# A change to a kernel

A Trainium2 kernel in Tile for eight cores. Each change is traced through the code before it is run; then its result is given, and at the end why.

## The inputs

From the reference program:

~~~python
D_MODEL = 1024
BATCH = 1
SEQ = 512
DEPTH = 1
CHUNK = 64
EPS = 1e-6
NEG_INF = -1e30
CONV_CH = 512
CONV_K = 31
N_Q_HEADS = 8
N_KV_HEADS = 2
HEAD_DIM = 64
Q_GROUP = N_Q_HEADS // N_KV_HEADS
ATTN_WIDTH = N_Q_HEADS * HEAD_DIM
KV_WIDTH = N_KV_HEADS * HEAD_DIM
WINDOW = 128
WINDOW_CHUNKS = WINDOW // CHUNK
BAND = WINDOW_CHUNKS * CHUNK
N_BRANCH = 2
OFF_CONV = 0
OFF_Q = OFF_CONV + 2 * CONV_CH
OFF_K = OFF_Q + ATTN_WIDTH
OFF_V = OFF_K + KV_WIDTH
OFF_GATE = OFF_V + KV_WIDTH
IN_COLS = OFF_GATE + N_BRANCH * D_MODEL
PEER_HEADS = 8
PEER_NKEYS = 128
PEER_N = PEER_NKEYS * PEER_NKEYS
PEER_QDIM = 256
PEER_HALF = PEER_QDIM // 2
PEER_TOPK = 16
PEER_BLOCK = 128
N_MOD = 6
kernel_name = "hybrid_conv_swa_peer_block"
_drawn_inputs = setup_float32
def setup_float32(seed: int = 0) -> dict:
    key = jax.random.key(0)
    ks = jax.random.split(key, 24)
    f32 = jnp.float32
    nrm = lambda k, shape, sc: jax.random.normal(k, shape, f32) * sc
    return {
        "x": nrm(ks[0], (BATCH, SEQ, D_MODEL), 1.0),
        "c": nrm(ks[1], (BATCH, D_MODEL), 1.0),
        "w_ada": nrm(ks[2], (DEPTH, D_MODEL, N_MOD * D_MODEL), D_MODEL ** -0.5),
        "b_ada": nrm(ks[3], (DEPTH, N_MOD * D_MODEL), 0.02),
        "g_norm1": 1.0 + nrm(ks[4], (DEPTH, D_MODEL), 0.02),
        "w_in": nrm(ks[5], (DEPTH, D_MODEL, IN_COLS), D_MODEL ** -0.5),
        "w_dw": nrm(ks[6], (DEPTH, CONV_K, CONV_CH), CONV_K ** -0.5),
        "b_dw": nrm(ks[7], (DEPTH, CONV_CH), 0.02),
        "ln_g": 1.0 + nrm(ks[8], (DEPTH, CONV_CH), 0.02),
        "ln_b": nrm(ks[9], (DEPTH, CONV_CH), 0.02),
        "w_conv_out": nrm(ks[10], (DEPTH, CONV_CH, D_MODEL), CONV_CH ** -0.5),
        "w_attn_out": nrm(ks[11], (DEPTH, ATTN_WIDTH, D_MODEL), ATTN_WIDTH ** -0.5),
        "attn_sinks": nrm(ks[12], (DEPTH, N_Q_HEADS), 0.5),
        "w_out": nrm(ks[13], (DEPTH, D_MODEL, D_MODEL), D_MODEL ** -0.5),
        "g_norm2": 1.0 + nrm(ks[14], (DEPTH, D_MODEL), 0.02),
        "w_pq": nrm(ks[15], (DEPTH, D_MODEL, PEER_HEADS * PEER_QDIM), D_MODEL ** -0.5),
        "sub_keys": nrm(ks[16], (DEPTH, PEER_HEADS, 2, PEER_NKEYS, PEER_HALF), PEER_HALF ** -0.5),
        "peer_u": nrm(ks[17], (DEPTH, PEER_N, D_MODEL), D_MODEL ** -0.5),
        "peer_v": nrm(ks[18], (DEPTH, PEER_N, D_MODEL), PEER_TOPK ** -0.5),
        "g_final": 1.0 + nrm(ks[19], (D_MODEL,), 0.02),
    }
def setup_float32(seed=0):
    import zlib
    import numpy as np
    out = dict(_drawn_inputs(seed))
    spreads = {}
    factors = {'b_ada': 2.745,
     'g_norm1': 5.462,
     'b_dw': 6.081,
     'ln_g': 27.589,
     'ln_b': 27.118,
     'attn_sinks': 8.0,
     'g_norm2': 16.569,
     'g_final': 7.839}
    for name, (base, spread) in spreads.items():
        noise = np.random.default_rng([zlib.crc32(name.encode()), seed]).standard_normal(out[name].shape)
        drawn = base * np.exp(spread * noise) if base else spread * noise
        out[name] = jnp.asarray(drawn.astype(out[name].dtype))
    for name, factor in factors.items():
        out[name] = (out[name] * factor).astype(out[name].dtype)
    return out
def setup_inputs():
    return {k: jnp.asarray(v).astype(jnp.bfloat16) for k, v in setup_float32(0).items()}
~~~

## The kernel

This version passes the check below. Parts that the changes do not touch are left out, as marked.

~~~python
import numpy as np
import concourse.bass as bass
from concourse import mybir
BF = mybir.dt.bfloat16
F32 = mybir.dt.float32
I32 = mybir.dt.int32
ALU = mybir.AluOpType
ACT = mybir.ActivationFunctionType
AX = mybir.AxisListType
GROUPS = [list(range(8))]
CORES = ("core_a", "core_b", "hbm")
EPS = 1e-6
def input_shard_spec():
    return {
        "w_ada": (None, None, CORES),
        "b_ada": (None, CORES),
        "w_dw": (None, None, CORES),
        "b_dw": (None, CORES),
        "attn_sinks": (None, CORES),
        "w_pq": (None, None, CORES),
        "peer_u": (None, CORES, None),
        "peer_v": (None, CORES, None),
    }
def _core_table():
    q = np.arange(64)[:, None]
    j = np.arange(128)[None, :]
    dist = np.abs(q + 64 - j).astype(np.float32)
    out = np.zeros((8, 128, 258), np.float32)
    for h in range(8):
        b = -(2.0 ** (-(h + 1))) * dist
        first = b.copy()
        first[:, :64] = -1e30
        out[h, :64, 0:128], out[h, 64:, 0:128] = first, b
        out[h, :64, 128:256], out[h, 64:, 128:256] = b, b
        out[h, :, 256 + h % 2] = 1.0
    return out
def kernel(tc, ins, outs):
    nc = tc.nc
    pid = nc.partition_id()
    V, S, T, P, SY = nc.vector, nc.scalar, nc.tensor, nc.gpsimd, nc.sync
    table = nc.inline_tensor(_core_table(), name="core_table")
    from contextlib import ExitStack
    with ExitStack() as st:
        sb = st.enter_context(tc.sbuf_pool(name="sb", bufs=1))
        ps = st.enter_context(tc.psum_pool(name="ps", bufs=1))
        cur = [sb]
        def tl(shape, dt, name, tag=None, bufs=None, pool=None):
            kw = {}
            if tag:
                kw["tag"] = tag
            if bufs:
                kw["bufs"] = bufs
            return (pool or cur[0]).tile(shape, dt, name=name, **kw)
        def mmt(name, shape=(128, 512), dt=F32):
            return ps.tile(list(shape), dt, name=name, tag="mm", bufs=3)
        def hht(name, shape=(128, 512), dt=F32):
            return ps.tile(list(shape), dt, name=name, tag="hh", bufs=2)
        def trt(name, shape=(128, 1024), dt=BF):
            return ps.tile(list(shape), dt, name=name, tag="tr", bufs=2)
        def smt(name, shape, dt=F32):
            return ps.tile(list(shape), dt, name=name, tag="sm", bufs=1)
        def bc(ap, shape):
            return ap.broadcast_to(shape)
        def rsqrt(name, xx, shape, steps=2, fill=lambda: None):
            yy = tl(shape, I32, name + "_y", tag="rq_y" + str(shape[1]))
            V.tensor_scalar(yy[:], xx.bitcast(I32), -0.5, float(0x5F3759DF), ALU.mult, ALU.add)
            yf = yy[:].bitcast(F32)
            uu = tl(shape, F32, name + "_u", tag="rq_u" + str(shape[1]))
            for _ in range(steps):
                fill()
                V.scalar_tensor_tensor(uu[:], yf, -0.5, yf, ALU.mult, ALU.mult)
                fill()
                V.tensor_tensor(uu[:], uu[:], xx, ALU.mult)
                fill()
                V.scalar_tensor_tensor(yf, uu[:], 1.5, yf, ALU.add, ALU.mult)
            return yf
        def rsqrt_act(name, xx, shape):
            yy = tl(shape, F32, name + "_y", tag="ra_y" + str(shape[1]))
            S.activation(yy[:], xx, ACT.Ln)
            S.activation(yy[:], yy[:], ACT.Exp, scale=-0.5)
            return yy[:]
        def after(inst, *befores):
            for b in befores:
                tc.add_manual_dep(inst.ins, b.ins.name,
                                  mybir.DependencyInfo(mybir.DependencyClass.Sync, mybir.DependencyReason.DATA),
                                  reason="load order")
            return inst
        bulk = []
        def load(out, in_, depth=4):
            d = SY.dma_start(out=out, in_=in_)
            if len(bulk) >= depth:
                after(d, bulk[-depth])
            bulk.append(d)
            return d
        def exchange(dst, src, pat, kind):
            with tc.collective(replica_groups=GROUPS, shared_outs=[dst], sems=1) as cc:
                inc = cc.remote_dma_broadcast_einops(dst, src, remote_sem=cc.sems[0], **{kind: pat})
                return cc.wait_inc(cc.sems[0], inc, acquire=[dst])
        def alltoall(dst, src):
            exchange(dst, src, "R p S f -> S p R f", "rearrange")
        def allgather(dst, src):
            return exchange(dst, src, "R p f -> S p R f", "repeat")
        wco = tl([128, 2, 4, 1024], BF, "wco", tag="L0")
        wout = tl([128, 8, 1024], BF, "wout", tag="L1")
        ust = [tl([128, 8, 1024], BF, "ust%d" % i, tag="L%d" % (2 + i)) for i in range(2)]
        wpq = tl([128, 8, 256], BF, "wpq")
        uT = tl([128, 8, 2048], BF, "uT")
        n2a = tl([128, 8, 8, 64], BF, "n2a")
        vec = tl([128, 38], F32, "vec")
        lnv = tl([128, 9], F32, "lnv")
        mod = tl([128, 8, 6], F32, "mod")
        G2 = tl([128, 8], F32, "G2")
        ga1h = tl([128, 8], F32, "ga1h")
        xoT = tl([128, 8, 64], F32, "xoT")
        kT16 = tl([128, 16, 128], BF, "kT16")
        ryy = tl([128, 8, 64], BF, "ryy")
        ryo = tl([128, 8, 64], BF, "ryo")
        rg = tl([128, 8, 128], BF, "rg")
        tab = tl([128, 258], F32, "tab")
        iota8 = tl([128, 128, 8], BF, "iota8")
        ident = tl([128, 128], BF, "ident")
# ... lines 122 to 124 left out
        ones1 = tl([1, 128], BF, "ones1")
# ... lines 126 to 128 left out
        SEG = [(0, 1, 16), (1, 1, 8), (2, 2, 5), (4, 4, 3), (8, 8, 1)]
        NS = sum(n * m for _, n, m in SEG)
# ... lines 131 to 133 left out
        manual = st.enter_context(ExitStack())
        ET = mybir.EngineType
        manual.enter_context(tc.manual_schedule(engines={ET.PE, ET.Activation, ET.DVE, ET.SP}))
# ... lines 137 to 146 left out
        rows2 = tl([16, 128], BF, "rows2")
        V.memset(rows2[:], 0.0)
        bz = tl([128, 5], F32, "bz")
        bzh = tl([128, 5], F32, "bzh")
# ... lines 151 to 158 left out
        id2 = tl([128, 64], BF, "id2")
# ... lines 160 to 167 left out
        up = tl([128, 544], BF, "up")
        P.memset(up[:], 0.0)
        rows = tl([38, 128], BF, "rows")
        S.dma_start(out=rows[0:8], in_=ins["c"][0].rearrange("(k p) -> k p", p=128))
        S.dma_start(out=rows[8:14], in_=ins["b_ada"][0].rearrange("(k p) -> k p", p=128))
        S.dma_start(out=rows[14:22], in_=ins["g_norm1"][0].rearrange("(k p) -> k p", p=128))
        S.dma_start(out=rows[22:30], in_=ins["g_norm2"][0].rearrange("(k p) -> k p", p=128))
        S.dma_start(out=rows[30:38], in_=ins["g_final"].rearrange("(k p) -> k p", p=128))
# ... lines 176 to 179 left out
        x = tl([128, 4, 1024], BF, "x", tag="e1")
# ... lines 181 to 183 left out
        win = tl([128, 8, 576], BF, "win", tag="e2")
        W = ins["w_in"][0].rearrange("(k p) n -> p k n", p=128)
# ... lines 186 to 191 left out
        SY.dma_start(out=tab[:], in_=table[bass.ds(pid, 1)].rearrange("o p j -> (o p) j"))
        SY.dma_start(out=rows2[0:15], in_=ins["w_dw"][0][0:30].rearrange("(i two) c -> i (two c)", two=2))
        SY.dma_start(out=rows2[15:16, 0:64], in_=ins["w_dw"][0][30:31])
        rows3 = tl([9, 128], BF, "rows3")
        SY.dma_start(out=rows3[0:4], in_=ins["ln_g"][0].rearrange("(k p) -> k p", p=128))
        SY.dma_start(out=rows3[4:8], in_=ins["ln_b"][0].rearrange("(k p) -> k p", p=128))
# ... lines 198 to 200 left out
        SY.dma_start(out=sink[:], in_=ins["attn_sinks"][:, :].broadcast_to([128, 1]))
        tp = trt("tp_rows", (128, 64))
        T.transpose(tp[:, 0:38], rows[:], ident[0:38, 0:38])
        V.tensor_copy(vec[:], tp[:, 0:38])
        cT, bada, g1v, g2v, gfv = vec[:, 0:8], vec[:, 8:14], vec[:, 14:22], vec[:, 22:30], vec[:, 30:38]
# ... lines 206 to 213 left out
        mps = smt("mod_ps", (128, 6, 2))
# ... lines 215 to 220 left out
        mod_in = allgather(mod[:], modo[:])
        wcr = [ins[n][0].rearrange("(r p) n -> p r n", p=128) for n in ("w_conv_out", "w_attn_out")]
        ur = ins["peer_u"][0].rearrange("(i p) d -> p i d", p=128)
# ... lines 224 to 226 left out
        xo = tl([64, 1024], BF, "xo")
        keys = tl([128, 16, 128], BF, "keys", tag="keys")
        for a in (1, 0):
            for i in range(4):
                d = load(wco[:, a, i], wcr[a][:, i])
                if len(bulk) == 1:
                    after(d, mod_in)
        load(xo[:], ins["x"][0][bass.ds(pid * 64, 64), :])
        for i in range(8):
            load(ust[0][:, i], ur[:, i])
# ... lines 237 to 254 left out
        sh1, sc1, ga1, sh2, sc2, ga2 = [mv[:, 8 * i:8 * i + 8] for i in range(6)]
        G1 = tl([128, 8], F32, "G1")
        V.scalar_tensor_tensor(G1[:], sc1, 1.0, g1v, ALU.add, ALU.mult)
        wg = tl([128, 8, 576], BF, "wg", tag="e0")
# ... lines 259 to 263 left out
        ms = tl([128, 4], F32, "ms")
        V.tensor_scalar(ms[:], ssq[:], 1.0 / 1024, EPS, ALU.mult, ALU.add)
        def wlo_step():
            k = wlo_step.k
            if k < 8:
                V.scalar_tensor_tensor(wlo[:, k], win[:, k, 0:128], G1[:, k:k + 1], wg[:, k, 0:128], ALU.mult, ALU.subtract)
            wlo_step.k += 1
# ... lines 271 to 281 left out
        S1 = tl([128, 8, 2], BF, "S1")
        V.tensor_copy(S1[:, :, 0], sh1)
        V.tensor_tensor(S1[:, :, 1], sh1, S1[:, :, 0], ALU.subtract)
        MB = [(0, 128), (128, 128), (256, 128), (384, 128), (512, 64)]
        bps = {}
        def zmm(m, extra=None, z=None):
            o0, n = MB[m]
            z = z or mmt("z%d" % m)
            for k in range(8):
                T.matmul(z[:n], wg[:, k, o0:o0 + n], xT[:, k, :], start=(k == 0), stop=(k == 7 and extra is None))
            if extra is not None:
                for k in range(8):
                    T.matmul(z[:n], extra[:, k], xT[:, k, :], start=False, stop=(k == 7))
            b = bps[m] = smt("bz%d" % m, (128, 2))
            for k in range(8):
                T.matmul(b[:n], win[:, k, o0:o0 + n], S1[:, k, :], start=(k == 0), stop=(k == 7))
            return z
        def zbias(m):
            n, b = MB[m][1], bps[m]
            V.tensor_copy(bz[:n, m:m + 1], b[:n, 0:1])
            V.tensor_tensor(bz[:n, m:m + 1], bz[:n, m:m + 1], b[:n, 1:2], ALU.add)
            V.tensor_scalar(bzh[:n, m:m + 1], bz[:n, m:m + 1], 0.5, None, ALU.mult)
# ... lines 304 to 317 left out
        for k in range(8):
            S.activation(wg[:, k, 256:384], win[:, k, 256:384], ACT.Copy, scale=G1[:, k:k + 1])
# ... lines 320 to 325 left out
        zbias(1)
        zt = tl([128, 512], F32, "zt", tag="b2")
        V.tensor_tensor(zt[:], zc[:], rb[:], ALU.mult)
        zb = tl([64, 512], BF, "zb")
        S.activation(zb[:], zt[64:128], ACT.Tanh, bias=bzh[64:128, 1:2], scale=0.5)
# ... lines 331 to 335 left out
        bias = tab[:, 0:256].rearrange("p (v j) -> p v j", v=2)
# ... lines 337 to 348 left out
        tp2 = trt("tp_rows2", (128, 64))
        T.transpose(tp2[:, 0:16], rows2[:], ident[0:16, 0:16])
        wd = tl([128, 16], F32, "wd")
        V.tensor_scalar(wd[:], tp2[:, 0:16], 0.5, None, ALU.mult)
# ... lines 353 to 355 left out
        par = [tab[:, 256:257], tab[:, 257:258]]
        idp = tl([128, 2, 64], BF, "idp")
        bdw = tl([128, 1], F32, "bdw")
        for a in range(2):
            V.tensor_scalar(idp[:, a], id2[:], par[a], None, ALU.mult)
        dwm = tl([128, 16, 128], BF, "dwm")
        for i in range(16):
            V.tensor_scalar(dwm[:, i], idp[:].rearrange("p a c -> p (a c)"), wd[:, i:i + 1], None, ALU.mult)
        for a in range(2):
            V.tensor_scalar(bdw[64 * a:64 * a + 64], lnv[64 * a:64 * a + 64, 8:9], par[a][64 * a:64 * a + 64], None, ALU.mult)
        yp = hht("yp")
        for i in range(16):
            T.matmul(yp[:], dwm[:, i, :], up[:, 2 * i:2 * i + 512], start=(i == 0), stop=(i == 15))
# ... lines 369 to 378 left out
        tpv = trt("tpv", (128, 8, 64))
# ... lines 380 to 384 left out
        sy = tl([128, 8, 64], BF, "sy")
        S.activation(sy[:].rearrange("p s t -> p (s t)"), yp[:], ACT.Identity, bias=bdw[:])
        alltoall(ryy[:], sy[:])
# ... lines 388 to 399 left out
        sg = tl([128, 8, 2, 64], BF, "sg")
        def gate(g):
            zbias(2 + g)
            gt = misc[:, 1 + g]
            V.tensor_tensor(gt, zg[g][:], rb[:], ALU.mult)
            S.activation(gt, gt, ACT.Tanh, bias=bzh[:, 2 + g:3 + g], scale=0.5)
            V.tensor_scalar(sg[:, :, g, :], gt.rearrange("p (s t) -> p s t", s=8), 1.0, None, ALU.add)
        zg[1] = zmm(3)
        gate(0)
        gate(1)
        alltoall(rg[:], sg[:].rearrange("p s g t -> p s (g t)"))
        def ut(n=1, eng="s"):
            for _ in range(n):
                i = ut.i
                ut.i += 1
                tpu = hht("tpu", (128, 1024), BF)
                for k in range(8):
                    T.transpose(tpu[:, k * 128:(k + 1) * 128], ust[i // 8][:, i % 8, k * 128:(k + 1) * 128], ident[:])
                (S.copy if eng == "s" else V.tensor_copy)(uT[:, :, i * 128:(i + 1) * 128], tpu[:].rearrange("p (k e) -> p k e", k=8))
        ut.i = 0
        V.scalar_tensor_tensor(G2[:], sc2, 1.0, g2v, ALU.add, ALU.mult)
        V.tensor_scalar(ga1h[:], ga1, 0.5, None, ALU.mult)
        tpo = trt("tpo", (128, 512))
        for k in range(8):
            T.transpose(tpo[:, k * 64:(k + 1) * 64], xo[:, k * 128:(k + 1) * 128], ident[0:64, 0:64])
        V.tensor_copy(xoT[:], tpo[:].rearrange("p (k c) -> p k c", k=8))
        def meansq(name, src, on, n, w=64):
            p = smt(name, (128, w))
            for r in range(n):
                T.matmul(p[:], on[:], src[:, r], start=(r == 0), stop=False)
            T.matmul(p[:], eps1[:], ones1[:, 0:w], start=False, stop=True)
            return p
        ut(2)
# ... lines 433 to 441 left out
        o4 = tl([128, 4, 64], BF, "o4")
# ... lines 443 to 448 left out
        lt = tl([128, 4, 64], F32, "lt")
        sy2 = tl([128, 4, 64], BF, "sy2")
# ... lines 451 to 454 left out
        for i in range(2):
# ... lines 456 to 460 left out
        S.activation(lt[:], d[:], ACT.Tanh, scale=0.5)
        warm = tl([1, 128], F32, "warm")
        S.activation(warm[:], ones1[:], ACT.Ln)
        V.scalar_tensor_tensor(sy2[:], lt[:], 1.0, d[:], ALU.add, ALU.mult)
        early.__exit__(None, None, None)
        cur[0] = st.enter_context(tc.sbuf_pool(name="late", bufs=1, reuse_waits="tile"))
        rg4 = rg[:].rearrange("p (g r) (m t) -> p g (r m) t", g=2, m=2)
        t2 = tl([128, 8, 64], F32, "t2")
# ... lines 469 to 478 left out
        mop = mmt("mop", (128, 8, 64))
# ... lines 480 to 484 left out
        V.tensor_tensor(h[:], mop[:], bc(ga1h[:].unsqueeze(2), [128, 8, 64]), ALU.mult)
        V.tensor_tensor(h[:], h[:], xoT[:], ALU.add)
        hsq = tl([128, 8, 64], BF, "hsq")
        S.activation(hsq[:], h[:], ACT.Square)
        hsp = meansq("hsp", hsq, on1024, 8)
        hn = tl([128, 8, 64], F32, "hn")
        V.tensor_tensor(hn[:], h[:], bc(G2[:].unsqueeze(2), [128, 8, 64]), ALU.mult)
        hr = rsqrt_act("hr", hsp[:], [128, 64])
# ... lines 493 to 496 left out
        for i in range(11):
            ut(1, "sv"[i % 2])
        manual.close()
        qs = tl([128, 8, 2, 64], BF, "qs")
        for c in range(2):
# ... lines 502 to 507 left out
        key = tl([128, 8, 128], I32, "key")
# ... lines 509 to 530 left out
        idx = tl([128, 8, 16, 16], BF, "idx", tag="fa", bufs=2)
# ... lines 532 to 551 left out
        S.activation(eb[:], eb[:], ACT.Exp)
# ... lines 553 to 570 left out
        tpq = trt("tpq", (128, 3, 64))
# ... lines 572 to 577 left out
        gel = tl([128, 16, 512], BF, "gel", tag="L2", pool=sb)
        for i in range(16):
            hp = hht("hp")
            for k in range(8):
                T.matmul(hp[:], uT[:, k, i * 128:(i + 1) * 128], n2a[:, :, k, :], start=(k == 0), stop=(k == 7))
            S.activation(gel[:, i], hp[:], ACT.Gelu)
        arxb = tl([128, 2, 8, 16, 32], BF, "arxb", tag="L3", pool=sb)
        for hf in range(2):
            asnd = tl([128, 8, 16, 32], BF, "asnd", bufs=2)
            asv = asnd[:].rearrange("p s i t -> p (s i) t")
            for g in range(4):
                t0 = hf * 32 + g * 8
                oj = tl([128, 128, 8], BF, "oj", bufs=2)
                oi = tl([128, 128, 8], BF, "oi", bufs=2)
                def pbc(q):
                    return bc(pkT[:, q, t0:t0 + 8].unsqueeze(1), [128, 128, 8])
                V.tensor_tensor(oi[:], iota8[:], pbc(0), ALU.is_equal)
                V.tensor_tensor(oj[:], iota8[:], pbc(1), ALU.is_equal)
                V.tensor_tensor(oi[:], oi[:], pbc(2), ALU.mult)
                for q4 in range(2):
# ... lines 598 to 602 left out
        gel5 = gel[:].rearrange("p i (r f t) -> p f i r t", r=8, f=2)
        h2 = tl([128, 8, 64], F32, "h2")
        fsq = tl([128, 8, 64], BF, "fsq")
        outr = outs[0][0].rearrange("(r f t) d -> f t r d", r=8, f=2)
        def project(hf, q):
            tk = slice(32 * hf, 32 * hf + 32)
            osnd = tl([128, 8, 4, 32], BF, "osnd", bufs=2)
            orx = tl([128, 8, 4, 32], BF, "orx", bufs=2)
            for dd in range(4):
                db = q * 4 + dd
                opp = mmt("opp", (128, 8, 32))
                for i in range(16):
                    T.matmul(opp[:], vs[i // 8][:, i % 8, db * 128:(db + 1) * 128], gel5[:, hf, i], start=(i == 0), stop=(i == 15))
                S.copy(osnd[:, :, dd, :], opp[:])
            alltoall(orx[:].rearrange("p r d t -> p r (d t)"), osnd[:].rearrange("p s d t -> p s (d t)"))
            osp = smt("osp", (128, 4, 32))
            for r in range(8):
                T.matmul(osp[:], ident[:], orx[:, r], start=(r == 0), stop=(r == 7))
            dbs = slice(q * 4, q * 4 + 4)
            V.tensor_tensor(h2[:, dbs, tk], osp[:], bc(ga2[:, dbs].unsqueeze(2), [128, 4, 32]), ALU.mult)
            V.tensor_tensor(h2[:, dbs, tk], h2[:, dbs, tk], h[:, dbs, tk], ALU.add)
            S.activation(fsq[:, dbs, tk], h2[:, dbs, tk], ACT.Square)
        def finish(hf):
            tk = slice(32 * hf, 32 * hf + 32)
            fsp = meansq("fsp", fsq[:, :, tk], on1024, 8, 32)
            fo = tl([128, 8, 32], F32, "fo", bufs=2)
            V.tensor_tensor(fo[:], h2[:, :, tk], bc(gfv.unsqueeze(2), [128, 8, 32]), ALU.mult)
            fr = rsqrt_act("fr%d" % hf, fsp[:], [128, 32])
            fb = tl([128, 8, 32], BF, "fb", bufs=2)
            V.tensor_tensor(fb[:], fo[:], bc(fr.unsqueeze(1), [128, 8, 32]), ALU.mult)
            tpf = trt("tpf", (128, 2, 128))
            for k in range(8):
                a = 32 * (k // 2)
                T.transpose(tpf[a:a + 32, k % 2], fb[:, k], ident[:])
            fs = tl([128, 256], BF, "fs", bufs=2)
            V.tensor_copy(fs[:], tpf[:].rearrange("p a b -> p (a b)"))
            fa = tl([128, 8, 256], BF, "fa", tag="fa", bufs=2)
            allgather(fa[:], fs[:])
            for a in range(4):
                (SY if a % 2 else S).dma_start(out=outr[hf][:, :, a * 256:(a + 1) * 256], in_=fa[a * 32:a * 32 + 32])
        for hf in range(2):
            for i in range(16):
                g4 = gel5[:, hf, i]
                V.tensor_tensor(g4, g4, arxb[:, hf, :, i, :], ALU.mult)
        project(0, 0)
        project(0, 1)
        project(1, 0)
        finish(0)
        project(1, 1)
        finish(1)
~~~

## The check

Each version is built for the chip and then run in the instruction-level simulator with its race detector on. The run must end, and the outputs must be finite and agree with the reference within bounds. A version can fail by a data race, a semaphore race, a deadlock, NaN or inf, wrong values, a read of memory that it has not written, or a refusal by the build. The simulator fills memory that was never written with NaN and refuses most reads of bytes that still belong to an earlier tile. Tile gives a tile its slot at its first write; tiles of one tag take their slots in the order in which the code first writes them, while other ready work may be reordered; a deadlock over slots is found when the kernel is built.

## Change 1, to the kernel above

~~~diff
--- before.py
+++ after.py
@@ -25,20 +25,26 @@
     q = np.arange(64)[:, None]
     j = np.arange(128)[None, :]
     dist = np.abs(q + 64 - j).astype(np.float32)
-    out = np.zeros((8, 128, 258), np.float32)
+    out = np.zeros((8, 128, 256), np.float32)
     for h in range(8):
         b = -(2.0 ** (-(h + 1))) * dist
         first = b.copy()
         first[:, :64] = -1e30
         out[h, :64, 0:128], out[h, 64:, 0:128] = first, b
         out[h, :64, 128:256], out[h, 64:, 128:256] = b, b
-        out[h, :, 256 + h % 2] = 1.0
+    return out
+def _parity_table():
+    out = np.zeros((8, 128, 3), np.float32)
+    for h in range(8):
+        out[h, :, h % 2] = 1.0
+    out[:, :64, 2], out[:, 64:, 2] = 1.0, 0.5
     return out
 def kernel(tc, ins, outs):
     nc = tc.nc
     pid = nc.partition_id()
     V, S, T, P, SY = nc.vector, nc.scalar, nc.tensor, nc.gpsimd, nc.sync
     table = nc.inline_tensor(_core_table(), name="core_table")
+    ptable = nc.inline_tensor(_parity_table(), name="parity_table")
     from contextlib import ExitStack
     with ExitStack() as st:
         sb = st.enter_context(tc.sbuf_pool(name="sb", bufs=1))
@@ -52,9 +58,9 @@
                 kw["bufs"] = bufs
             return (pool or cur[0]).tile(shape, dt, name=name, **kw)
         def mmt(name, shape=(128, 512), dt=F32):
-            return ps.tile(list(shape), dt, name=name, tag="mm", bufs=3)
+            return ps.tile(list(shape), dt, name=name, tag="mm", bufs=2)
         def hht(name, shape=(128, 512), dt=F32):
-            return ps.tile(list(shape), dt, name=name, tag="hh", bufs=2)
+            return ps.tile(list(shape), dt, name=name, tag="hh", bufs=3)
         def trt(name, shape=(128, 1024), dt=BF):
             return ps.tile(list(shape), dt, name=name, tag="tr", bufs=2)
         def smt(name, shape, dt=F32):
@@ -74,11 +80,6 @@
                 fill()
                 V.scalar_tensor_tensor(yf, uu[:], 1.5, yf, ALU.add, ALU.mult)
             return yf
-        def rsqrt_act(name, xx, shape):
-            yy = tl(shape, F32, name + "_y", tag="ra_y" + str(shape[1]))
-            S.activation(yy[:], xx, ACT.Ln)
-            S.activation(yy[:], yy[:], ACT.Exp, scale=-0.5)
-            return yy[:]
         def after(inst, *befores):
             for b in befores:
                 tc.add_manual_dep(inst.ins, b.ins.name,
@@ -106,7 +107,8 @@
         wpq = tl([128, 8, 256], BF, "wpq")
         uT = tl([128, 8, 2048], BF, "uT")
         n2a = tl([128, 8, 8, 64], BF, "n2a")
-        vec = tl([128, 38], F32, "vec")
+        vca = tl([128, 14], F32, "vca")
+        vec = tl([128, 24], F32, "vec")
         lnv = tl([128, 9], F32, "lnv")
         mod = tl([128, 8, 6], F32, "mod")
         G2 = tl([128, 8], F32, "G2")
@@ -116,7 +118,8 @@
         ryy = tl([128, 8, 64], BF, "ryy")
         ryo = tl([128, 8, 64], BF, "ryo")
         rg = tl([128, 8, 128], BF, "rg")
-        tab = tl([128, 258], F32, "tab")
+        tab = tl([128, 256], F32, "tab")
+        ptab = tl([128, 3], F32, "ptab")
         iota8 = tl([128, 128, 8], BF, "iota8")
         ident = tl([128, 128], BF, "ident")
         on512 = tl([128, 128], BF, "on512")
@@ -147,7 +150,6 @@
         rows2 = tl([16, 128], BF, "rows2")
         V.memset(rows2[:], 0.0)
         bz = tl([128, 5], F32, "bz")
-        bzh = tl([128, 5], F32, "bzh")
         V.memset(bz[:], 0.0)
         ones_b = tl([128, 128], BF, "ones_b")
         V.memset(ones_b[:], 1.0)
@@ -167,16 +169,20 @@
         P.memset(vT[:, 0:64], 0.0)
         up = tl([128, 544], BF, "up")
         P.memset(up[:], 0.0)
-        rows = tl([38, 128], BF, "rows")
-        S.dma_start(out=rows[0:8], in_=ins["c"][0].rearrange("(k p) -> k p", p=128))
-        S.dma_start(out=rows[8:14], in_=ins["b_ada"][0].rearrange("(k p) -> k p", p=128))
-        S.dma_start(out=rows[14:22], in_=ins["g_norm1"][0].rearrange("(k p) -> k p", p=128))
-        S.dma_start(out=rows[22:30], in_=ins["g_norm2"][0].rearrange("(k p) -> k p", p=128))
-        S.dma_start(out=rows[30:38], in_=ins["g_final"].rearrange("(k p) -> k p", p=128))
+        rowa = tl([14, 128], BF, "rowa")
+        SY.dma_start(out=rowa[0:8], in_=ins["c"][0].rearrange("(k p) -> k p", p=128))
+        S.dma_start(out=rowa[8:14], in_=ins["b_ada"][0].rearrange("(k p) -> k p", p=128))
+        S.dma_start(out=rows2[0:15], in_=ins["w_dw"][0][0:30].rearrange("(i two) c -> i (two c)", two=2))
+        S.dma_start(out=rows2[15:16, 0:64], in_=ins["w_dw"][0][30:31])
+        S.dma_start(out=ptab[:], in_=ptable[bass.ds(pid, 1)].rearrange("o p j -> (o p) j"))
+        rows = tl([24, 128], BF, "rows")
+        S.dma_start(out=rows[0:8], in_=ins["g_norm1"][0].rearrange("(k p) -> k p", p=128))
         wada = tl([128, 8, 768], BF, "wada", tag="e0")
         wr = ins["w_ada"][0].rearrange("(k p) n -> p k n", p=128)
         for i in range(3):
             SY.dma_start(out=wada[:, :, 256 * i:256 * i + 256], in_=wr[:, :, 256 * i:256 * i + 256])
+        SY.dma_start(out=rows[8:16], in_=ins["g_norm2"][0].rearrange("(k p) -> k p", p=128))
+        SY.dma_start(out=rows[16:24], in_=ins["g_final"].rearrange("(k p) -> k p", p=128))
         x = tl([128, 4, 1024], BF, "x", tag="e1")
         xr = ins["x"][0].rearrange("(t p) d -> p t d", p=128)
         for i in range(4):
@@ -190,8 +196,6 @@
             d0, n, off = pieces[i]
             SY.dma_start(out=win[:, :, d0:d0 + n], in_=W[:, :, bass.ds(off, n)])
         SY.dma_start(out=tab[:], in_=table[bass.ds(pid, 1)].rearrange("o p j -> (o p) j"))
-        SY.dma_start(out=rows2[0:15], in_=ins["w_dw"][0][0:30].rearrange("(i two) c -> i (two c)", two=2))
-        SY.dma_start(out=rows2[15:16, 0:64], in_=ins["w_dw"][0][30:31])
         rows3 = tl([9, 128], BF, "rows3")
         SY.dma_start(out=rows3[0:4], in_=ins["ln_g"][0].rearrange("(k p) -> k p", p=128))
         SY.dma_start(out=rows3[4:8], in_=ins["ln_b"][0].rearrange("(k p) -> k p", p=128))
@@ -200,9 +204,10 @@
         sink = tl([128, 1], BF, "sink")
         SY.dma_start(out=sink[:], in_=ins["attn_sinks"][:, :].broadcast_to([128, 1]))
         tp = trt("tp_rows", (128, 64))
-        T.transpose(tp[:, 0:38], rows[:], ident[0:38, 0:38])
-        V.tensor_copy(vec[:], tp[:, 0:38])
-        cT, bada, g1v, g2v, gfv = vec[:, 0:8], vec[:, 8:14], vec[:, 14:22], vec[:, 22:30], vec[:, 30:38]
+        T.transpose(tp[:, 0:14], rowa[:], ident[0:14, 0:14])
+        V.tensor_copy(vca[:], tp[:, 0:14])
+        cT, bada = vca[:, 0:8], vca[:, 8:14]
+        g1v, g2v, gfv = vec[:, 0:8], vec[:, 8:16], vec[:, 16:24]
         th = tl([128, 8], F32, "th")
         S.activation(th[:], cT, ACT.Tanh, scale=0.5)
         V.tensor_scalar(th[:], th[:], 0.5, 0.5, ALU.mult, ALU.add)
@@ -211,6 +216,18 @@
         cc2 = tl([128, 8, 2], BF, "cc2")
         V.tensor_copy(cc2[:, :, 0], cond[:])
         V.tensor_tensor(cc2[:, :, 1], cond[:], cc2[:, :, 0], ALU.subtract)
+        tp2 = trt("tp_rows2", (128, 64))
+        T.transpose(tp2[:, 0:16], rows2[:], ident[0:16, 0:16])
+        wd = tl([128, 16], F32, "wd")
+        V.tensor_scalar(wd[:], tp2[:, 0:16], 0.5, None, ALU.mult)
+        par = [ptab[:, 0:1], ptab[:, 1:2]]
+        idp = tl([128, 2, 64], BF, "idp")
+        bdw = tl([128, 1], F32, "bdw")
+        for a in range(2):
+            V.tensor_scalar(idp[:, a], id2[:], par[a], None, ALU.mult)
+        dwm = tl([128, 16, 128], BF, "dwm")
+        for i in range(8):
+            V.tensor_scalar(dwm[:, i], idp[:].rearrange("p a c -> p (a c)"), wd[:, i:i + 1], None, ALU.mult)
         mps = smt("mod_ps", (128, 6, 2))
         for m in range(6):
             for k in range(8):
@@ -219,6 +236,11 @@
         V.tensor_tensor(modo[:], mps[:, :, 0], bada, ALU.add)
         V.tensor_tensor(modo[:], modo[:], mps[:, :, 1], ALU.add)
         mod_in = allgather(mod[:], modo[:])
+        tpb = trt("tp_g", (128, 64))
+        T.transpose(tpb[:, 0:24], rows[:], ident[0:24, 0:24])
+        V.tensor_copy(vec[:], tpb[:, 0:24])
+        for i in range(8, 16):
+            V.tensor_scalar(dwm[:, i], idp[:].rearrange("p a c -> p (a c)"), wd[:, i:i + 1], None, ALU.mult)
         wcr = [ins[n][0].rearrange("(r p) n -> p r n", p=128) for n in ("w_conv_out", "w_attn_out")]
         ur = ins["peer_u"][0].rearrange("(i p) d -> p i d", p=128)
         wor = ins["w_out"][0].rearrange("(k p) n -> p k n", p=128)
@@ -226,14 +248,14 @@
         kr = ins["sub_keys"][0].rearrange("h s (g a) d -> (h s g) a d", a=16)
         xo = tl([64, 1024], BF, "xo")
         keys = tl([128, 16, 128], BF, "keys", tag="keys")
+        for i in range(8):
+            d = load(ust[0][:, i], ur[:, i])
+            if i == 0:
+                after(d, mod_in)
         for a in (1, 0):
             for i in range(4):
-                d = load(wco[:, a, i], wcr[a][:, i])
-                if len(bulk) == 1:
-                    after(d, mod_in)
+                load(wco[:, a, i], wcr[a][:, i])
         load(xo[:], ins["x"][0][bass.ds(pid * 64, 64), :])
-        for i in range(8):
-            load(ust[0][:, i], ur[:, i])
         for i in range(8):
             load(wout[:, i], wor[:, i])
         for i in range(2):
@@ -261,6 +283,9 @@
             V.tensor_scalar(wg[:, k, 0:128], win[:, k, 0:128], G1[:, k:k + 1], None, ALU.mult)
         for k in range(8):
             S.activation(wg[:, k, 128:256], win[:, k, 128:256], ACT.Copy, scale=G1[:, k:k + 1])
+        S1 = tl([128, 8, 2], BF, "S1")
+        V.tensor_copy(S1[:, :, 0], sh1)
+        V.tensor_tensor(S1[:, :, 1], sh1, S1[:, :, 0], ALU.subtract)
         ms = tl([128, 4], F32, "ms")
         V.tensor_scalar(ms[:], ssq[:], 1.0 / 1024, EPS, ALU.mult, ALU.add)
         def wlo_step():
@@ -279,9 +304,6 @@
         for a in range(2):
             for t in range(4):
                 V.tensor_scalar(dg[:, a, t], ident[:], rhl[:, a, t:t + 1], None, ALU.mult)
-        S1 = tl([128, 8, 2], BF, "S1")
-        V.tensor_copy(S1[:, :, 0], sh1)
-        V.tensor_tensor(S1[:, :, 1], sh1, S1[:, :, 0], ALU.subtract)
         MB = [(0, 128), (128, 128), (256, 128), (384, 128), (512, 64)]
         bps = {}
         def zmm(m, extra=None, z=None):
@@ -294,13 +316,13 @@
                     T.matmul(z[:n], extra[:, k], xT[:, k, :], start=False, stop=(k == 7))
             b = bps[m] = smt("bz%d" % m, (128, 2))
             for k in range(8):
-                T.matmul(b[:n], win[:, k, o0:o0 + n], S1[:, k, :], start=(k == 0), stop=(k == 7))
+                for a in range(2):
+                    T.matmul(b[:n, 0:1], win[:, k, o0:o0 + n], S1[:, k, a:a + 1], start=(k + a == 0), stop=(k + a == 8))
             return z
         def zbias(m):
             n, b = MB[m][1], bps[m]
-            V.tensor_copy(bz[:n, m:m + 1], b[:n, 0:1])
-            V.tensor_tensor(bz[:n, m:m + 1], bz[:n, m:m + 1], b[:n, 1:2], ALU.add)
-            V.tensor_scalar(bzh[:n, m:m + 1], bz[:n, m:m + 1], 0.5, None, ALU.mult)
+            sc = {0: 1.0, 4: 1.0, 1: ptab[:, 2:3], 2: 0.5, 3: 0.5}[m]
+            V.tensor_scalar(bz[:n, m:m + 1], b[:n, 0:1], sc, None, ALU.mult)
         zq = zmm(0, wlo)
         rbp = hht("rbp")
         for a in range(2):
@@ -315,19 +337,27 @@
         qT = tl([64, 512], F32, "qT")
         V.tensor_scalar(qT[:], qk[0:64], bz[0:64, 0:1], 0.125, ALU.add, ALU.mult)
         S.activation(kT[:, 64:], qk[64:128], ACT.Identity, bias=bz[64:128, 0:1])
-        for k in range(8):
-            S.activation(wg[:, k, 256:384], win[:, k, 256:384], ACT.Copy, scale=G1[:, k:k + 1])
         zc = zmm(1)
         zv = zmm(4)
         sp = hht("sp", (128, 4, 128))
         for c in range(8):
             h0 = 64 * (c % 2)
             T.matmul(sp[h0:h0 + 64, c // 2, :], qT[:, 64 * c:64 * c + 64], kT[:, 64 * c:64 * c + 128], start=True, stop=True)
+        def ut(n=1, eng="s"):
+            for _ in range(n):
+                i = ut.i
+                ut.i += 1
+                tpu = hht("tpu", (128, 1024), BF)
+                for k in range(8):
+                    T.transpose(tpu[:, k * 128:(k + 1) * 128], ust[i // 8][:, i % 8, k * 128:(k + 1) * 128], ident[:])
+                (S.copy if eng == "s" else V.tensor_copy)(uT[:, :, i * 128:(i + 1) * 128], tpu[:].rearrange("p (k e) -> p k e", k=8))
+        ut.i = 0
+        ut(3)
         zbias(1)
         zt = tl([128, 512], F32, "zt", tag="b2")
         V.tensor_tensor(zt[:], zc[:], rb[:], ALU.mult)
         zb = tl([64, 512], BF, "zb")
-        S.activation(zb[:], zt[64:128], ACT.Tanh, bias=bzh[64:128, 1:2], scale=0.5)
+        S.activation(zb[:], zt[64:128], ACT.Tanh, bias=bz[64:128, 1:2], scale=0.5)
         za = tl([64, 512], BF, "za")
         V.tensor_scalar(za[:], zt[0:64], bz[0:64, 1:2], None, ALU.add)
         V.scalar_tensor_tensor(up[0:64, 30:542], zb[:], 1.0, za[:], ALU.add, ALU.mult)
@@ -346,26 +376,17 @@
         for i in range(4):
             S.activation(s[:, i], s[:, i], ACT.Exp, bias=nm[:, i:i + 1], accum_out=den[:, i:i + 1])
         S.activation(es[:], nm[:], ACT.Exp, bias=sinkf[:])
-        tp2 = trt("tp_rows2", (128, 64))
-        T.transpose(tp2[:, 0:16], rows2[:], ident[0:16, 0:16])
-        wd = tl([128, 16], F32, "wd")
-        V.tensor_scalar(wd[:], tp2[:, 0:16], 0.5, None, ALU.mult)
+        for k in range(8):
+            S.activation(wg[:, k, 256:384], win[:, k, 256:384], ACT.Copy, scale=G1[:, k:k + 1])
+        yp = hht("yp")
+        for i in range(16):
+            T.matmul(yp[:], dwm[:, i, :], up[:, 2 * i:2 * i + 512], start=(i == 0), stop=(i == 15))
         tp3 = trt("tp_rows3", (128, 64))
         T.transpose(tp3[:, 0:9], rows3[:], ident[0:9, 0:9])
         V.tensor_copy(lnv[:], tp3[:, 0:9])
-        par = [tab[:, 256:257], tab[:, 257:258]]
-        idp = tl([128, 2, 64], BF, "idp")
-        bdw = tl([128, 1], F32, "bdw")
-        for a in range(2):
-            V.tensor_scalar(idp[:, a], id2[:], par[a], None, ALU.mult)
-        dwm = tl([128, 16, 128], BF, "dwm")
-        for i in range(16):
-            V.tensor_scalar(dwm[:, i], idp[:].rearrange("p a c -> p (a c)"), wd[:, i:i + 1], None, ALU.mult)
         for a in range(2):
             V.tensor_scalar(bdw[64 * a:64 * a + 64], lnv[64 * a:64 * a + 64, 8:9], par[a][64 * a:64 * a + 64], None, ALU.mult)
-        yp = hht("yp")
-        for i in range(16):
-            T.matmul(yp[:], dwm[:, i, :], up[:, 2 * i:2 * i + 512], start=(i == 0), stop=(i == 15))
+        ut(2)
         zbias(4)
         misc = tl([128, 4, 512], F32, "misc", tag="e1")
         V.tensor_tensor(misc[0:64, 0], zv[0:64], rb[0:64], ALU.mult)
@@ -376,15 +397,15 @@
         V.tensor_tensor(pb[:], s[:], bc(den[:].unsqueeze(2), [128, 4, 128]), ALU.mult)
         for k in range(8):
             V.tensor_scalar(wg[:, k, 384:512], win[:, k, 384:512], G1[:, k:k + 1], None, ALU.mult)
+        sy = tl([128, 8, 64], BF, "sy")
+        S.activation(sy[:].rearrange("p s t -> p (s t)"), yp[:], ACT.Identity, bias=bdw[:])
+        alltoall(ryy[:], sy[:])
         tpv = trt("tpv", (128, 8, 64))
         for c in range(8):
             T.transpose(tpv[:, c], vT[:, 64 * c:64 * c + 128], ident[0:64, 0:64])
         vn = tl([128, 8, 128], BF, "vn")
         S.activation(vn[:, :, 0:64], tpv[:], ACT.Copy, scale=par[0])
         V.tensor_scalar(vn[:, :, 64:128], tpv[:], par[1], None, ALU.mult)
-        sy = tl([128, 8, 64], BF, "sy")
-        S.activation(sy[:].rearrange("p s t -> p (s t)"), yp[:], ACT.Identity, bias=bdw[:])
-        alltoall(ryy[:], sy[:])
         tpp = trt("tpp", (128, 4, 128))
         for i in range(4):
             T.transpose(tpp[:, i], pb[:, i], ident[:])
@@ -399,37 +420,21 @@
         alltoall(ryo[:], so[:])
         sg = tl([128, 8, 2, 64], BF, "sg")
         def gate(g):
-            zbias(2 + g)
             gt = misc[:, 1 + g]
             V.tensor_tensor(gt, zg[g][:], rb[:], ALU.mult)
-            S.activation(gt, gt, ACT.Tanh, bias=bzh[:, 2 + g:3 + g], scale=0.5)
+            S.activation(gt, gt, ACT.Tanh, bias=bz[:, 2 + g:3 + g], scale=0.5)
             V.tensor_scalar(sg[:, :, g, :], gt.rearrange("p (s t) -> p s t", s=8), 1.0, None, ALU.add)
+        zbias(2)
         zg[1] = zmm(3)
         gate(0)
-        gate(1)
-        alltoall(rg[:], sg[:].rearrange("p s g t -> p s (g t)"))
-        def ut(n=1, eng="s"):
-            for _ in range(n):
-                i = ut.i
-                ut.i += 1
-                tpu = hht("tpu", (128, 1024), BF)
-                for k in range(8):
-                    T.transpose(tpu[:, k * 128:(k + 1) * 128], ust[i // 8][:, i % 8, k * 128:(k + 1) * 128], ident[:])
-                (S.copy if eng == "s" else V.tensor_copy)(uT[:, :, i * 128:(i + 1) * 128], tpu[:].rearrange("p (k e) -> p k e", k=8))
-        ut.i = 0
-        V.scalar_tensor_tensor(G2[:], sc2, 1.0, g2v, ALU.add, ALU.mult)
-        V.tensor_scalar(ga1h[:], ga1, 0.5, None, ALU.mult)
-        tpo = trt("tpo", (128, 512))
-        for k in range(8):
-            T.transpose(tpo[:, k * 64:(k + 1) * 64], xo[:, k * 128:(k + 1) * 128], ident[0:64, 0:64])
-        V.tensor_copy(xoT[:], tpo[:].rearrange("p (k c) -> p k c", k=8))
+        zbias(3)
+        ut(2)
         def meansq(name, src, on, n, w=64):
             p = smt(name, (128, w))
             for r in range(n):
                 T.matmul(p[:], on[:], src[:, r], start=(r == 0), stop=False)
             T.matmul(p[:], eps1[:], ones1[:, 0:w], start=False, stop=True)
             return p
-        ut(2)
         y4 = tl([128, 4, 64], BF, "y4")
         V.tensor_tensor(y4[:], ryy[:, 0::2], ryy[:, 1::2], ALU.add)
         mup = smt("mup", (128, 64))
@@ -439,6 +444,8 @@
         V.tensor_tensor(d[:], y4[:], bc(mup[:].unsqueeze(1), [128, 4, 64]), ALU.subtract)
         dsq = tl([128, 4, 64], BF, "dsq")
         S.activation(dsq[:], d[:], ACT.Square)
+        gate(1)
+        alltoall(rg[:], sg[:].rearrange("p s g t -> p s (g t)"))
         o4 = tl([128, 4, 64], BF, "o4")
         V.tensor_tensor(o4[:], ryo[:, 0::2], ryo[:, 1::2], ALU.add)
         vap = meansq("vap", dsq, on512, 4)
@@ -452,16 +459,21 @@
         for m in range(8):
             for r in range(4):
                 T.matmul(bbp[:, m], wco[:, 1, r, m * 128:(m + 1) * 128], o4[:, r], start=(r == 0), stop=(r == 3))
+        ut(2)
+        S.activation(lt[:], d[:], ACT.Tanh, scale=0.5)
+        V.scalar_tensor_tensor(sy2[:], lt[:], 1.0, d[:], ALU.add, ALU.mult)
+        V.scalar_tensor_tensor(G2[:], sc2, 1.0, g2v, ALU.add, ALU.mult)
+        V.tensor_scalar(ga1h[:], ga1, 0.5, None, ALU.mult)
+        tpo = trt("tpo", (128, 512))
+        for k in range(8):
+            T.transpose(tpo[:, k * 64:(k + 1) * 64], xo[:, k * 128:(k + 1) * 128], ident[0:64, 0:64])
+        V.tensor_copy(xoT[:], tpo[:].rearrange("p (k c) -> p k c", k=8))
         for i in range(2):
             tpk = trt("tpk")
             for j in range(8):
                 T.transpose(tpk[:, j * 128:(j + 1) * 128], keys[:, i * 8 + j], ident[:])
             S.copy(kT16[:].rearrange("p h (g a) -> p a h g", a=16)[:, i * 8:i * 8 + 8],
                    tpk[:].rearrange("p (a h g) -> p a h g", a=8, g=8))
-        S.activation(lt[:], d[:], ACT.Tanh, scale=0.5)
-        warm = tl([1, 128], F32, "warm")
-        S.activation(warm[:], ones1[:], ACT.Ln)
-        V.scalar_tensor_tensor(sy2[:], lt[:], 1.0, d[:], ALU.add, ALU.mult)
         early.__exit__(None, None, None)
         cur[0] = st.enter_context(tc.sbuf_pool(name="late", bufs=1, reuse_waits="tile"))
         rg4 = rg[:].rearrange("p (g r) (m t) -> p g (r m) t", g=2, m=2)
@@ -482,22 +494,30 @@
                 T.matmul(mop[:, m], wout[:, k, m * 128:(m + 1) * 128], mg[:, k], start=(k == 0), stop=(k == 7))
         ut(1)
         h = tl([128, 8, 64], F32, "h")
-        V.tensor_tensor(h[:], mop[:], bc(ga1h[:].unsqueeze(2), [128, 8, 64]), ALU.mult)
-        V.tensor_tensor(h[:], h[:], xoT[:], ALU.add)
         hsq = tl([128, 8, 64], BF, "hsq")
-        S.activation(hsq[:], h[:], ACT.Square)
+        for a in range(2):
+            ks = slice(4 * a, 4 * a + 4)
+            V.tensor_tensor(h[:, ks], mop[:, ks], bc(ga1h[:, ks].unsqueeze(2), [128, 4, 64]), ALU.mult)
+            V.tensor_tensor(h[:, ks], h[:, ks], xoT[:, ks], ALU.add)
+            S.activation(hsq[:, ks], h[:, ks], ACT.Square)
         hsp = meansq("hsp", hsq, on1024, 8)
         hn = tl([128, 8, 64], F32, "hn")
         V.tensor_tensor(hn[:], h[:], bc(G2[:].unsqueeze(2), [128, 8, 64]), ALU.mult)
-        hr = rsqrt_act("hr", hsp[:], [128, 64])
+        hr = rsqrt("hr", hsp[:], [128, 64])
         n2 = tl([128, 8, 64], BF, "n2")
         V.tensor_tensor(hn[:], hn[:], bc(hr.unsqueeze(1), [128, 8, 64]), ALU.mult)
         V.tensor_tensor(n2[:], hn[:], bc(sh2.unsqueeze(2), [128, 8, 64]), ALU.add)
         allgather(n2a[:].rearrange("p r k t -> p r (k t)"), n2[:].rearrange("p k t -> p (k t)"))
-        for i in range(11):
-            ut(1, "sv"[i % 2])
-        manual.close()
+        while ut.i < 16:
+            ut(1, "sv"[ut.i % 2])
         qs = tl([128, 8, 2, 64], BF, "qs")
+        gel = tl([128, 16, 512], BF, "gel", tag="L2", pool=sb)
+        def hidden(*tiles):
+            for i in tiles:
+                hp = hht("hp")
+                for k in range(8):
+                    T.matmul(hp[:], uT[:, k, i * 128:(i + 1) * 128], n2a[:, :, k, :], start=(k == 0), stop=(k == 7))
+                S.activation(gel[:, i], hp[:], ACT.Gelu)
         for c in range(2):
             qp = mmt("qp")
             for k in range(8):
@@ -505,6 +525,7 @@
             (V.tensor_copy if c else S.copy)(qs[:, :, c, :], qp[:].rearrange("p (s t) -> p s t", s=8))
         qb = tl([128, 8, 2, 64], BF, "qb")
         alltoall(qb[:].rearrange("p h c t -> p h (c t)"), qs[:].rearrange("p s c t -> p s (c t)"))
+        hidden(0, 1)
         key = tl([128, 8, 128], I32, "key")
         for i in range(2):
             scp = mmt("scp", (128, 4, 128))
@@ -528,6 +549,7 @@
         vq = vv[:].rearrange("p (h q) k -> p h q k", q=2)
         idi = tl([128, 8, 16], I32, "idi")
         V.tensor_scalar(idi[:], vv[:].bitcast(I32), 127, None, ALU.bitwise_and)
+        hidden(2, 3)
         idx = tl([128, 8, 16, 16], BF, "idx", tag="fa", bufs=2)
         S.copy(idx[:], bc(idi[:].unsqueeze(3), [128, 8, 16, 16]))
         cand = tl([128, 4, NS], F32, "cand")
@@ -549,6 +571,7 @@
             V.max(best[:, g, 8:16], ck2[:, g])
         eb = tl([128, 4, 16], F32, "eb")
         V.tensor_tensor(eb[:], best[:], bc(best[:, :, 0:1], [128, 4, 16]), ALU.subtract)
+        hidden(4, 5)
         S.activation(eb[:], eb[:], ACT.Exp)
         pa = tl([128, 4, 2, 16], I32, "pa")
         V.tensor_scalar(pa[:, :, 0], best[:].bitcast(I32), 4, 15, ALU.logical_shift_right, ALU.bitwise_and)
@@ -568,6 +591,7 @@
         V.tensor_reduce(esum[:], eb[:], AX.X, ALU.add)
         V.reciprocal(esum[:], esum[:])
         V.tensor_tensor(pk[:, 2].rearrange("p (h k) -> p h k", h=4), eb[:], bc(esum[:].unsqueeze(2), [128, 4, 16]), ALU.mult)
+        hidden(6, 7, 8)
         tpq = trt("tpq", (128, 3, 64))
         for q in range(3):
             for h2 in range(2):
@@ -575,12 +599,6 @@
                 T.transpose(tpq[a:a + 64, q], pk[a:a + 64, q], ident[a:a + 64, a:a + 64])
         pkT = tl([128, 3, 64], BF, "pkT")
         V.tensor_copy(pkT[:], tpq[:])
-        gel = tl([128, 16, 512], BF, "gel", tag="L2", pool=sb)
-        for i in range(16):
-            hp = hht("hp")
-            for k in range(8):
-                T.matmul(hp[:], uT[:, k, i * 128:(i + 1) * 128], n2a[:, :, k, :], start=(k == 0), stop=(k == 7))
-            S.activation(gel[:, i], hp[:], ACT.Gelu)
         arxb = tl([128, 2, 8, 16, 32], BF, "arxb", tag="L3", pool=sb)
         for hf in range(2):
             asnd = tl([128, 8, 16, 32], BF, "asnd", bufs=2)
@@ -594,6 +612,7 @@
                 V.tensor_tensor(oi[:], iota8[:], pbc(0), ALU.is_equal)
                 V.tensor_tensor(oj[:], iota8[:], pbc(1), ALU.is_equal)
                 V.tensor_tensor(oi[:], oi[:], pbc(2), ALU.mult)
+                hidden(*{0: (9,), 1: (10,), 2: (11,), 4: (12,), 6: (13,)}.get(hf * 4 + g, ()))
                 for q4 in range(2):
                     ap_ = mmt("aps", (128, 4, 128))
                     for tt in range(4):
@@ -601,52 +620,65 @@
                     S.copy(asv[:, :, g * 8 + q4 * 4:g * 8 + q4 * 4 + 4], ap_[:].rearrange("p t i -> p i t"))
             alltoall(arxb[:, hf].rearrange("p r i t -> p r (i t)"), asnd[:].rearrange("p s i t -> p s (i t)"))
         gel5 = gel[:].rearrange("p i (r f t) -> p f i r t", r=8, f=2)
+        hidden(14, 15)
+        gel5 = gel[:].rearrange("p i (r f t) -> p f i r t", r=8, f=2)
         h2 = tl([128, 8, 64], F32, "h2")
         fsq = tl([128, 8, 64], BF, "fsq")
         outr = outs[0][0].rearrange("(r f t) d -> f t r d", r=8, f=2)
-        def project(hf, q):
-            tk = slice(32 * hf, 32 * hf + 32)
+        def gate_experts(hf, tiles):
+            for i in tiles:
+                g4 = gel5[:, hf, i]
+                V.tensor_tensor(g4, g4, arxb[:, hf, :, i, :], ALU.mult)
+        def project(hf, d0, n, between=None):
             osnd = tl([128, 8, 4, 32], BF, "osnd", bufs=2)
             orx = tl([128, 8, 4, 32], BF, "orx", bufs=2)
-            for dd in range(4):
-                db = q * 4 + dd
-                opp = mmt("opp", (128, 8, 32))
+            for dd in range(n):
+                db = d0 + dd
+                opp = hht("opp", (128, 8, 32))
                 for i in range(16):
                     T.matmul(opp[:], vs[i // 8][:, i % 8, db * 128:(db + 1) * 128], gel5[:, hf, i], start=(i == 0), stop=(i == 15))
                 S.copy(osnd[:, :, dd, :], opp[:])
-            alltoall(orx[:].rearrange("p r d t -> p r (d t)"), osnd[:].rearrange("p s d t -> p s (d t)"))
+                if between and dd in between:
+                    between[dd]()
+            src = osnd[:].rearrange("p s d t -> p s (d t)")[:, :, 0:32 * n]
+            dst = orx[:].rearrange("p r d t -> p r (d t)")[:, :, 0:32 * n]
+            alltoall(dst, src)
+            return hf, d0, n, orx
+        def combine(hf, d0, n, orx):
+            tk = slice(32 * hf, 32 * hf + 32)
             osp = smt("osp", (128, 4, 32))
             for r in range(8):
-                T.matmul(osp[:], ident[:], orx[:, r], start=(r == 0), stop=(r == 7))
-            dbs = slice(q * 4, q * 4 + 4)
-            V.tensor_tensor(h2[:, dbs, tk], osp[:], bc(ga2[:, dbs].unsqueeze(2), [128, 4, 32]), ALU.mult)
+                T.matmul(osp[:, 0:n], ident[:], orx[:, r, 0:n], start=(r == 0), stop=(r == 7))
+            dbs = slice(d0, d0 + n)
+            V.tensor_tensor(h2[:, dbs, tk], osp[:, 0:n], bc(ga2[:, dbs].unsqueeze(2), [128, n, 32]), ALU.mult)
             V.tensor_tensor(h2[:, dbs, tk], h2[:, dbs, tk], h[:, dbs, tk], ALU.add)
             S.activation(fsq[:, dbs, tk], h2[:, dbs, tk], ACT.Square)
-        def finish(hf):
+        fbs = {}
+        def normalize(hf):
             tk = slice(32 * hf, 32 * hf + 32)
             fsp = meansq("fsp", fsq[:, :, tk], on1024, 8, 32)
             fo = tl([128, 8, 32], F32, "fo", bufs=2)
             V.tensor_tensor(fo[:], h2[:, :, tk], bc(gfv.unsqueeze(2), [128, 8, 32]), ALU.mult)
-            fr = rsqrt_act("fr%d" % hf, fsp[:], [128, 32])
-            fb = tl([128, 8, 32], BF, "fb", bufs=2)
-            V.tensor_tensor(fb[:], fo[:], bc(fr.unsqueeze(1), [128, 8, 32]), ALU.mult)
+            fr = rsqrt("fr%d" % hf, fsp[:], [128, 32])
+            fbs[hf] = tl([128, 8, 32], BF, "fb", bufs=2)
+            V.tensor_tensor(fbs[hf][:], fo[:], bc(fr.unsqueeze(1), [128, 8, 32]), ALU.mult)
+        def gather(hf):
             tpf = trt("tpf", (128, 2, 128))
             for k in range(8):
                 a = 32 * (k // 2)
-                T.transpose(tpf[a:a + 32, k % 2], fb[:, k], ident[:])
+                T.transpose(tpf[a:a + 32, k % 2], fbs[hf][:, k], ident[:])
             fs = tl([128, 256], BF, "fs", bufs=2)
             V.tensor_copy(fs[:], tpf[:].rearrange("p a b -> p (a b)"))
             fa = tl([128, 8, 256], BF, "fa", tag="fa", bufs=2)
             allgather(fa[:], fs[:])
             for a in range(4):
                 (SY if a % 2 else S).dma_start(out=outr[hf][:, :, a * 256:(a + 1) * 256], in_=fa[a * 32:a * 32 + 32])
-        for hf in range(2):
-            for i in range(16):
-                g4 = gel5[:, hf, i]
-                V.tensor_tensor(g4, g4, arxb[:, hf, :, i, :], ALU.mult)
-        project(0, 0)
-        project(0, 1)
-        project(1, 0)
-        finish(0)
-        project(1, 1)
-        finish(1)
+        gate_experts(0, range(16))
+        gate_experts(1, range(16))
+        p0 = project(0, 0, 4)
+        p1 = project(0, 4, 4, {1: lambda: combine(*p0)})
+        p2 = project(1, 0, 4, {1: lambda: combine(*p1), 2: lambda: normalize(0)})
+        p3 = project(1, 4, 4, {0: lambda: gather(0), 1: lambda: combine(*p2)})
+        combine(*p3)
+        normalize(1)
+        gather(1)
~~~

### Trace

1. The diff in order.
 - Tables: `table` shrinks to 256 columns; new `ptable` [8,128,3].
 - PSUM tags: "mm" 3→2, "hh" 2→3.
 - `rsqrt_act` removed. `vec` split into `vca` [128,14] and `vec` [128,24]; `tab` 256 wide, new `ptab`; `bzh` removed.
 - Row loads split into `rowa` and `rows`; `rows2` and `ptab` loaded early on ACT's queue.
 - `wd`, `idp`, `dwm` built around the mod matmuls; `tp_g` transpose added after the allgather.
 - Load order: `ust[0]` before `wco`.
 - `S1` earlier; bias matmuls use one column; `zbias` scales.
 - `ut` defined early: `ut(3)`, then `ut(2)` several times; `wg` 256:384, `yp`, `sy` moved.
 - `gate` split from `zbias`; `h` in halves; `rsqrt` replaces `rsqrt_act`; `manual.close()` removed.
 - `hidden` spread out; the tail split into `project`, `combine`, `normalize`, `gather`.

2. PSUM space. Tags take 2 + 3 + 2 + 1 = 8 banks, as 3 + 2 + 2 + 1 did. The largest tile, `tpu` (128,1024) BF, is 2048 bytes, and `opp` (128,8,32) F32 is 1024. Each fits one bank.

3. Parity table. For h = 5, `out[h, :, h % 2] = 1.0` sets column 1; column 2 is 1.0 in partitions 0..63 and 0.5 above. `par = [ptab[:, 0:1], ptab[:, 1:2]]` takes the values the old columns 256 and 257 held. The `ptab` DMA precedes its first reader, `idp`.

4. Rows. `rowa` 0:8 is c and 8:14 is b_ada; `cT` and `bada` read `vca[:, 0:8]` and `vca[:, 8:14]`. `rows` 0:8, 8:16, 16:24 are g_norm1, g_norm2, g_final, matching the three slices of `vec`. All 24 partitions are written before `T.transpose(tpb[:, 0:24], rows[:], ...)`, and `vec` is copied before `G1` reads `g1v`. `rows2` keeps its `V.memset` ahead of both DMAs. Every row has a writer.

5. "tr" has two slots: `tp_rows`, `tp_rows2`, then `tp_g`. The third can use the slot freed by the `vca` copy, which does not depend on `tp_g`. `dwm` 0..7 then 8..15 covers all 16 before `yp`.

6. Bias matmuls. k=0,a=0 has start true; k=0,a=1 has k+a=1, no start; k=1,a=0 likewise; only k=7,a=1 gives 8 for stop. One group of 16 adds hi and lo parts in column 0. As the Trainium skill's PSUM page states, a first matmul clears the bits and later ones add, so one start is right. `zbias(1)` scales rows 64..127 by 0.5, for the tanh with `scale=0.5`; `za` reads rows 0..63 unscaled. m=2,3 are halved and feed only tanh. Values match.

7. "sm", one slot. `zv = zmm(4)` writes `bz4`, which needs `bz1` released by `zbias(1)`, coded later on DVE. `zbias(1)` needs only the `bz1` matmuls and `ptab`, so DVE reaches it while PE waits. `zbias(2)` precedes `zmm(3)`; `zbias(3)` precedes `mup`. No cycle.

8. "mm", two slots. `zq`, `zc`, then `zv` in the slot of `zq`, released by the q/k evacuation. `zmm(3)` can take the slot of `zv`, released by the multiply into `misc[0:64, 0]`, while `zg[0]` holds the other; that multiply depends on `zv` and `rb`, neither of which needs `zmm(3)`. The line creating `zg[0]` is left out.

9. "hh" around `ut(3)`: can `tpu` starve behind `sp`? `sp` is read by the score ops, coded after the `up` write on DVE, which needs `zb` on ACT, which follows the three `S.copy` of `ut(3)`. So if the third `tpu` had to take the slot of `sp`, ACT, DVE and PE would form a cycle. With three slots: `sp` holds one; `rbp` is released by forming `rb`, before `zc`; `tpu` 0 and 1 take the others. `tpu` 2 comes third after `sp`, so a fixed rotation would land on `sp`. Slots however come from a free pool at first write: `tpu` 0 is freed by its `S.copy`, which needs nothing but its transposes. That slot serves `tpu` 2, and the cycle does not form.

10. Later `ut(2)`: `yp` holds one slot until `sy`, and two `tpu` fit in the others. `while ut.i < 16` ends at exactly 16 whatever the left-out calls add.

11. `wg[:, k, 256:384]` now follows the exps. Its reader `zmm(2)` sits in left-out lines; no printed reader precedes the new place.

12. `rsqrt` on `hsp`: `V.tensor_scalar` reads PSUM as int32, and `V.tensor_tensor(uu[:], uu[:], xx, ALU.mult)` has one PSUM input. The Trainium skill on PSUM allows VectorE one tensor input there, so it is legal. Two Newton steps leave about 5e-6 relative error, below bf16. Any left-out caller of `rsqrt_act` cannot be seen; both printed callers changed.

13. Halved `h`: slices 0:4 and 4:8 cover 8; `hsq` is complete before `meansq`.

14. `gel` in tag "L2" first written by `hidden(0, 1)`, after all 16 transposes, so `ust[0]` is free. Tiles: 0-1, 2-3, 4-5, 6-8, then at hf*4+g = 0,1,2,4,6 tiles 9..13, then 14-15. Sixteen, each once, before `gate_experts`. `arxb` in "L3" follows the last `ust[1]` read.

15. Tail. `combine(*p0)` runs in project p1, when p0 exists; p1 is combined at dd=1 of p2, before `normalize(0)` at dd=2. So `h2` and `fsq` of half 0 are whole. `orx` slots: p2 reuses that of p0, read by then; p3 that of p1, read in p2. `osnd` likewise waits on finished sends. `0:32 * n` with n=4 is 128, the full row. `fbs[0]` is written before `gather(0)`. `osp` and `fsp` share "sm" in order, each evacuated by DVE or ACT ops that precede the next need.

16. `manual.close()` gone: the four engines keep code order to the end, and `st` still closes the stack. In code order each hidden matmul has its inputs earlier, `n2a` by allgather and `uT` by copies, so for these inputs no engine waits on its own later instruction.

17. Weighing: no printed line gives a definite fault. The riskiest new access is the third `tpu` in `ut(3)` while `sp` is held, closed by the `S.copy` that frees an earlier `tpu`; a slot deadlock is the main residue, then the unseen `ust[1]` load and `zmm(2)`. The forecast is a pass.

Verdict before the run: it passes the check (chance of passing: 69 in 100).

### Result

The version passed the check.

## Why change 1 passed

A near version deadlocked:

~~~text
concourse.bass_interp.DeadlockException: Deadlock detected!
Tile mup_803 (needed by I-804, InstMatmult from kernel.py::441) is waiting for a slot of tag 'sm' of pool 'ps' (bufs=1); all of that tag's slots are held by bz3_760.
If the tiles on a line above must be live at the same time, raise bufs= for their tag or give some of them another tag.
Core 0, ins I-805, InstMatmult from kernel.py::441 deadlocked waiting for instruction I-804, InstMatmult from kernel.py::441 to start in instruction I-805
Core 0, ins I-806, InstMatmult from kernel.py::441 deadlocked waiting for instruction I-805, InstMatmult from kernel.py::441 to start in instruction I-806
[cut]
~~~

From that version to this one:

~~~diff
--- before.py
+++ after.py
@@ -421,11 +421,12 @@
         sg = tl([128, 8, 2, 64], BF, "sg")
         def gate(g):
-            zbias(2 + g)
             gt = misc[:, 1 + g]
             V.tensor_tensor(gt, zg[g][:], rb[:], ALU.mult)
             S.activation(gt, gt, ACT.Tanh, bias=bz[:, 2 + g:3 + g], scale=0.5)
             V.tensor_scalar(sg[:, :, g, :], gt.rearrange("p (s t) -> p s t", s=8), 1.0, None, ALU.add)
+        zbias(2)
         zg[1] = zmm(3)
         gate(0)
+        zbias(3)
         ut(2)
         def meansq(name, src, on, n, w=64):
~~~

The version holds at tag "sm", which has `bufs=1`. `zmm(3)` leaves `bz3` in that one slot, and the next tile of the tag is `mup`. The change moves `gate(1)` below the ops that read `mup`, so a `zbias` inside `gate` would come too late. The line that keeps it right is `zbias(3)`, directly after `gate(0)`: its `V.tensor_scalar(bz[:n, m:m + 1], b[:n, 0:1], sc, None, ALU.mult)` is the read of `bz3` that lets the slot go before `mup` needs it.

The near version lacks that line and has `zbias(2 + g)` in `gate`. Its message says `mup_803` waits for a slot of 'sm', all held by `bz3_760`. The rest of the circle is read from the code: the `V.tensor_tensor` with `mup[:].unsqueeze(1)`, which writes `d`, waits for `mup`. DVE is in the `manual_schedule` list, so `gate(1)`, and with it the read of `bz3`, stays behind that op. The deciding rule, that a tag's next tile waits until a slot is released, is in the message; the order comes from the code.

`zbias(2)`, also moved, is not what the message names: in `gate(0)` it would still read `bz2` without needing `zmm(3)` to finish.

The trace in hindsight. Step 7 decided it: "`zbias(3)` precedes `mup`. No cycle." is the order whose absence stopped the near version, though the step did not name the DVE op on `mup` as the other half of the circle. The result settles the open doubts for this build and simulator: the third `tpu` beside `sp` in step 9, the load of `ust[1]` in step 10 and the place of `zmm(2)` in step 11. Step 8 rested on the left-out line that makes `zg[0]`, step 9 on the left-out score ops, steps 10 and 11 on left-out lines. The run on a chip is not run.

To carry over. When a block that reads a single-slot PSUM tile is moved later on an engine kept in code order, check that the tile's last read still comes before any op on that engine that needs the tag's next tile.
